# A change to a kernel

A Trainium2 kernel in raw Bass. Each change is traced through the code before it is run; then its result is given, and at the end why.

## The inputs

From the reference program:

~~~python
D_MODEL = 1024
BATCH = 1
SEQ = 256
DEPTH = 4
N_MIXERS = 3
N_GDN = (DEPTH + 2) // 3
N_SB = (DEPTH + 1) // 3
N_DSA = DEPTH // 3
D_FF = 2816
NORM_EPS = 1e-6
ROPE_THETA = 500000.0
Q_BLOCK = 128
GDN_HEADS = 8
GDN_HEAD_DIM = 128
GDN_DIM = GDN_HEADS * GDN_HEAD_DIM
GDN_CONV = 4
GDN_CHUNK = 64
GDN_IN = 4 * GDN_DIM + 2 * GDN_HEADS
SB_HEADS = 8
SB_HEAD_DIM = 128
SB_DIM = SB_HEADS * SB_HEAD_DIM
DSA_HEADS = 8
DSA_Q_RANK = 384
DSA_KV_RANK = 256
DSA_ROPE_DIM = 32
DSA_NOPE_DIM = 96
DSA_QK_DIM = DSA_ROPE_DIM + DSA_NOPE_DIM
DSA_V_DIM = 128
DSA_IDX_HEADS = 8
DSA_IDX_DIM = 64
DSA_TOPK_MAX = 256
DSA_IN = DSA_Q_RANK + DSA_KV_RANK + DSA_ROPE_DIM + DSA_IDX_DIM + DSA_IDX_HEADS
DEPTH_2 = 2
GRID_W = 64
CTX_LEN = 256
HEAD_DIM = 64
NA_HEADS = D_MODEL // 2 // HEAD_DIM
NA_WIN_ROWS = 8
NA_WIN_COLS = 16
DIFF_HEAD_DIM = 64
DIFF_V_DIM = 2 * DIFF_HEAD_DIM
DIFF_HEADS = D_MODEL // 2 // DIFF_V_DIM
NA_WIDTH = NA_HEADS * HEAD_DIM
DIFF_V_WIDTH = DIFF_HEADS * DIFF_V_DIM
def setup_inputs(seed=0):
    out = dict(first_inputs(seed))
    for name, value in second_inputs(seed + 1).items():
        if name != "x":
            out[name + "_2"] = value
    return out
def setup_inputs(seed=0):
    import zlib
    import numpy as np
    out = dict(_drawn_inputs(seed))
    spreads = {}
    factors = {'dsa_ckv_norm': 7.393, 'na_rpb_2': 5.021}
    for name, (base, spread) in spreads.items():
        noise = np.random.default_rng([zlib.crc32(name.encode()), seed]).standard_normal(out[name].shape)
        drawn = base * np.exp(spread * noise) if base else spread * noise
        out[name] = jnp.asarray(drawn.astype(out[name].dtype))
    for name, factor in factors.items():
        out[name] = (out[name] * factor).astype(out[name].dtype)
    return out
~~~

## The kernel

This version passes the check below. Parts that the changes do not touch are left out, as marked.

~~~python
from contextlib import ExitStack
import numpy as np
import concourse.bass as bass
from concourse import mybir
F32, F32R = mybir.dt.float32, mybir.dt.float32r
ALU, ACT, AX = mybir.AluOpType, mybir.ActivationFunctionType, mybir.AxisListType
P = 128
T = 256
D = 1024
KC = D // P
F = 2816
STEPS = F // 256
SLOTS = 3
PW = KC * 256
# ... lines 15 to 21 left out
def op_list():
    ops = []
    for i in range(4):
        ops.append(("ffn", f"ffn1_{i}", dict(x="x", a=f"ffn1_norm{i}")))
        ops.append((("gdn", "sb", "dsa")[i % 3], f"mix_{i}", dict(x="x", a=f"mix_norm{i}", j=i // 3)))
# ... lines 27 to 51 left out
UPDATES = ("ffn", "gdn", "sb", "dsa", "attn", "conv", "final")
H_COUNT = dict(ffn=8, final=0, mod=0, rows=0, gdn=16, sb=16, dsa=21, attn=24, conv=16)
NORMS = dict(ffn=1, final=1, mod=0, rows=0, gdn=1, sb=1, dsa=1, attn=2, conv=1)
# ... lines 55 to 65 left out
def gdn_uses():
    u = ["norm", "gates"] + [f"qkv{p}" for p in range(12)] + [f"z{p}" for p in range(4)] + ["cols"]
    for half in range(2):
# ... lines 69 to 73 left out
        for lv in range(len(LEVELS)):
            u += [f"X{half}{lv}{g}" for g in "AB"]
# ... lines 76 to 86 left out
def sb_uses():
    u = ["norm"] + [f"qk{p}" for p in range(8)] + [f"v{p}" for p in range(4)]
# ... lines 89 to 93 left out
MIXER_USES["sb"], PIECES_OF["sb"] = sb_uses, sb_pieces
TOPK = min(256, T // 4)
BLK = T + P
def dsa_uses():
    u = ["norm", "p0", "p1", "p2", "p3", "n1", "n2", "kr", "wt", "qi0", "qi1", "ri0", "ri1", "q0", "q1", "q2", "q3"]
# ... lines 99 to 110 left out
def attn_uses():
    u = ["norm_c"] + CTX_PROJ[:4] + ["norm"] + CTX_PROJ[4:] + LAT_PROJ[:10] + ["rq0", "rq1"] + LAT_PROJ[10:] + ["rk0", "rk1"]
# ... lines 113 to 122 left out
def conv_uses():
    return ["norm"] + [f"{n}{p}" for p in range(4) for n in ("cg", "hh", "bg")]
# ... lines 125 to 144 left out
CONST_WIDTHS = dict(ident=P, ones=P, half_ones=P, suffix=P, causal=P, strict=P, levels=(len(LEVELS) + 1) * P,
# ... lines 146 to 151 left out
def bank_uses(kind):
    if kind == "ffn":
        return ["norm"] + [f"{n}{s}" for s in range(STEPS) for n in ("gate", "up")]
    if kind == "final":
        return ["norm"]
# ... lines 157 to 161 left out
PIECES = dict(ffn=3 * STEPS, final=0, mod=0, rows=0, gdn=21, sb=16, dsa=13, attn=24, conv=16)
def schedule(ops):
    ns = u = 0
    starts, use = [], {}
    for kind, name, _ in ops:
        starts.append(dict(ns=ns, u=u))
        for label in bank_uses(kind):
# ... lines 169 to 171 left out
    return starts, use, dict(ns=ns, u=u)
class Chain:
    def __init__(self, eng, sem):
        self.eng, self.sem, self.n, self.at = eng, sem, 0, lambda c: c
    def mark(self, ins):
        ins.then_inc(self.sem, 1)
        self.n += 1
    def wait(self):
        self.eng.wait_ge(self.sem, self.at(self.n))
# ... lines 181 to 183 left out
def build(nc, wts, vec_d, const_d, x_d, c_d, bias_d, mods_d, out, ops):
    starts, use, total = schedule(ops)
    with ExitStack() as ctx:
        def sb(name, shape, dt=F32):
            return ctx.enter_context(nc.sbuf_tensor(name, shape, dt))
        def sem(name):
            return ctx.enter_context(nc.semaphore(name))
        raw = sb("raw", [P, SLOTS, PW])
        w_hi = sb("w_hi", [P, SLOTS, PW], F32R)
        w_lo = sb("w_lo", [P, SLOTS, PW], F32R)
        x = sb("x", [P, KC, T])
        c = sb("c", [P, KC, T])
        h = sb("h", [P, KC, T])
        h_hi = sb("h_hi", [P, KC, T], F32R)
        h_lo = sb("h_lo", [P, KC, T], F32R)
        hid_hi = sb("hid_hi", [P, 2, NB], F32R)
        hid_lo = sb("hid_lo", [P, 2, NB], F32R)
        vec = sb("vec", [P, NCOL])
# ... lines 202 to 207 stand in the diff
        silu_cc = sb("silu_cc", [P, KC, 2])
        small = sb("small", [P, 64])
        sq = h
        def col(name, k=0, n=1):
            at = COL[name][0] + k
            return vec[:, at:at + n]
        def cst(name, a=0, b=None):
            at, w = CONST[name]
            return const[:, at + a:at + (w if b is None else b)]
        def area(at, *shape):
            n = int(np.prod(shape))
            v = arena[:, at:at + n]
            if len(shape) == 1:
                return v
# ... lines 222 to 245 left out
        f_sq, f_rr = area(5120, 4 * T), area(6144, 4 * T)
        sq_late = area(3072 + 4 * PW, KC, T)
        m_raw, m_prod = area(3072, 2, PW), area(3072 + 2 * PW, 2, PW)
        m_rows = c[:].rearrange("p (w a) b -> p w (a b)", w=2)
        n_bias = c
        landed = [sem(f"landed{i}") for i in range(SLOTS)]
        loaded = sem("loaded")
        hi_ready = sem("hi_ready")
        lo_ready = sem("lo_ready")
        w_used = sem("w_used")
        filled = sem("filled")
        taken = sem("taken")
        acc_full = sem("acc_full")
        x_new = sem("x_new")
        c_new = sem("c_new")
# ... lines 261 to 266 stand in the diff
        e_ready = sem("e_ready")
        hid_hi_ready = sem("hid_hi_ready")
        hid_lo_ready = sem("hid_lo_ready")
        mod_landed = [sem(f"mod_landed{q}") for q in range(2)]
        mod_products = sem("mod_products")
        mod_sums = sem("mod_sums")
        silu_c = sem("silu_c")
        silu_e = sem("silu_e")
        stored = sem("stored")
        act_steps = sem("act_steps")
        dve_steps = sem("dve_steps")
        named = {}
        def stage(name):
            if name not in named:
                named[name] = sem(name)
            return named[name]
        def before(i, what):
            if what == "h":
                return sum(H_COUNT[k] for k, _, _ in ops[:i])
            if what == "norm":
                return sum(norms(k) for k, _, _ in ops[:i])
            if what == "ffn":
                return sum(k == "ffn" for k, _, _ in ops[:i])
            if what == "x":
                return 8 * sum(k in UPDATES and p.get("x") == "x" for k, _, p in ops[:i])
            if what == "c":
                return 8 * sum(k in UPDATES and p.get("x") == "c" for k, _, p in ops[:i])
            if what == "gdn_ops":
                return sum(k == "gdn" for k, _, _ in ops[:i])
            if what in PIECES:
                return sum(k == what for k, _, _ in ops[:i])
            raise KeyError(what)
        def mods_before(i):
            return sum(len(mod_jobs(name)) for _, name, _ in ops[:i] if name in MOD_OPS)
        def h_writes(h0):
            return h0 - KC * sum(k in ("sb", "dsa", "attn") and before(i + 1, "h") <= h0 for i, (k, _, _) in enumerate(ops))
# ... lines 303 to 311 left out
        def wait_full(eng, name, label):
            kind, number = full_by[name, label]
            eng.wait_ge(w_used if kind == "piece" else filled, number + 1)
        full_by, fills_so_far = {}, 0
        for (name, label), u in use.items():
# ... lines 317 to 358 left out
        def _(pe):
# ... lines 360 to 371 left out
            def across(ns, o, h_at=None, at=static, kc=KC, k=0, ku=0):
                pe.wait_ge(lo_ready, at(ns + 1, k))
                for q in range(kc):
                    if h_at is not None:
                        pe.wait_ge(h_lo_ready, h_at + q + 1)
                    for b in range(2):
                        m = products(o[:, b * T:(b + 1) * T], slab(ns % SLOTS, q * 256 + b * P),
                                     (h_hi[:, q, :], h_lo[:, q, :]), q == 0 and b == 0, q == kc - 1)
                return m.then_inc(w_used, 1)
            def along(ns, o, kc=KC):
                pe.wait_ge(lo_ready, ns + 1)
                for q in range(kc):
                    for t in range(2):
                        s = ns % SLOTS
                        m = products(o[:, t * 256:(t + 1) * 256],
# ... lines 387 to 400 stand in the diff
                q = step % 2
                for m in range(KC):
                    for j in range(2):
                        o = acc[:, m // 2, (m % 2) * T:(m % 2 + 1) * T]
                        mm = products(o, slab(ns % SLOTS, j * D + m * P),
                                      (hid_hi[:, q, j * T:(j + 1) * T], hid_lo[:, q, j * T:(j + 1) * T]),
                                      first and j == 0 and m % 2 == 0, last and j == 1)
                    if last and m % 2 == 1 and m < KC - 1:
                        mm.then_inc(acc_full, 1)
                mm.then_inc(w_used, 1)
            def ffn(i, name, prm):
                s = starts[i]
                ns, u0 = s["ns"], s["u"] + 1
                hid0 = STEPS * before(i, "ffn")
# ... lines 415 to 421 stand in the diff
                across(ns + 1, bank(u0 + 1))
                if before(i, "x"):
                    pe.wait_ge(x_new, before(i, "x"))
                if before(i, "c"):
                    pe.wait_ge(c_new, before(i, "c"))
                def step(st, at, first=False):
                    q = ns + 2 + 3 * (st - 1)
                    across(q, bank(u0 + 2 * st, at, 4), at=at, k=6)
                    across(q + 1, bank(u0 + 2 * st + 1, at, 4), at=at, k=6)
                    down(q + 2, hid0 + st - 1, at, 6, 2, first=first)
                step(1, static, first=True)
                step(2, static)
                with pe.Fori(0, (STEPS - 3) // 2) as r:
                    for st in (3, 4):
                        step(st, lambda a, k: r * k + a)
# ... lines 437 to 439 left out
            def rows(i, name, prm):
                pe.wait_ge(silu_c, 1)
                for r in range(4):
                    o, w = bank(use[name, f"row{r}"]), r // 2
                    for q in range(4):
                        v = silu_cc[:, 4 * (r % 2) + q, w:w + 1].to_broadcast([P, P])
                        m = nc.tensor.matmul(o[:, q * P:(q + 1) * P], v, cst("ident"), start=True, stop=True)
                    m.then_inc(filled, 1)
            def mod(i, name, prm):
                pass
            def final(i, name, prm):
                norm_sum(i, name)
# ... lines 452 to 457 left out
            def gdn(i, name, prm):
# ... lines 459 to 461 left out
                norm_sum(i, name)
# ... lines 463 to 471 left out
                for t in range(2):
                    m = tr(o[:, 40 * t:40 * t + 40], g_rows[:, t * P:(t + 1) * P], cst("ident")[0:40, 0:40])
                m.then_inc(filled, 1)
                def sums(n):
                    pe.wait_ge(stage("gdn_sq"), 8 * g + n + 1)
                    mm(put(f"ss{n}"), cst("ones"), h[:, 2 * (n % 2):2 * (n % 2) + 2, :], start=True, stop=True).then_inc(filled, 1)
                for half in range(2):
                    heads = range(half * HALF, half * HALF + HALF)
                    sums(heads[0])
                    for n in heads:
                        o = put(f"rows{n}")
                        for r in range(2):
                            pick = cst("ident", 32 * r + n, 32 * r + n + 1)[0:40, :].to_broadcast([40, P])
                            m = mm(o[:, r * T:(r + 1) * T], pick, g_rows, start=True, stop=True)
                        m.then_inc(filled, 1)
# ... lines 487 to 492 left out
                        m.then_inc(filled, 1)
# ... lines 494 to 496 left out
                        for j, a in enumerate((g_v[:, n, 0:P], g_v[:, n, P:T], g_k[:, n, 0:P])):
                            m = tr(o[:, j * P:(j + 1) * P], a, cst("ident"))
                        m.then_inc(filled, 1)
# ... lines 500 to 502 left out
                    for a, grp in enumerate("AB"):
                        o = put(f"vt{half}{grp}")
                        for b in range(4):
                            m = tr(o[:, b * P:(b + 1) * P], g_u[:, 4 * a + b, :], cst("ident"))
                        m.then_inc(filled, 1)
                    for lv in range(nl):
                        pe.wait_ge(stage("gdn_lts"), nl * k + lv + 1)
                        for a, grp in enumerate("AB"):
                            o = put(f"X{half}{lv}{grp}")
# ... lines 512 to 514 left out
                            m.then_inc(filled, 1)
                        for a, grp in enumerate("AB"):
                            held(f"X{half}{lv}{grp}")
                            for label, lh, rh in (("Y", g_u, g_xs), ("YT", g_xs, g_u)):
                                if label == "YT" or lv < nl - 1:
# ... lines 520 to 522 left out
                                    m.then_inc(filled, 1)
# ... lines 524 to 527 left out
                    m.then_inc(filled, 1)
# ... lines 529 to 532 left out
                    m.then_inc(filled, 1)
# ... lines 534 to 537 left out
                    m.then_inc(filled, 1)
# ... lines 539 to 542 left out
                    m.then_inc(filled, 1)
                    held(f"u1_{half}")
                    for j in range(2):
# ... lines 546 to 551 left out
                        m.then_inc(filled, 1)
                    for j in range(2):
                        pe.wait_ge(stage("gdn_osq"), 2 * k + j + 1)
                        mm(put(f"os{half}{j}"), cst("ones"), g_lts[:, j, 0:4, :].rearrange("p a b -> p (a b)"), start=True, stop=True).then_inc(filled, 1)
# ... lines 556 to 559 left out
            def sb(i, name, prm):
                ns, h0, e = starts[i]["ns"], before(i, "h"), HEADS * before(i, "sb")
                put = lambda label: bank(use[name, label])
                mm = nc.tensor.matmul
                norm_sum(i, name)
                for p in range(8):
                    across(ns + p, put(f"qk{p}"), h_at=h0 if p == 0 else None)
                for p in range(4):
                    along(ns + 8 + p, put(f"v{p}"))
                pe.wait_ge(taken, use[name, "v3"] + 1)
                for n in range(HEADS + 2):
                    if n < HEADS:
                        o = put(f"z{n}")
                        mm(o[:, 0:T], s_k[:, n, 0:P], s_q[:, n, :], start=True, stop=True)
                        mm(o[:, T:T + P], s_k[:, n, P:T], s_q[:, n, P:T], start=True, stop=True).then_inc(filled, 1)
                    if 1 <= n <= HEADS:
                        o, sp = put(f"s{n - 1}"), s_sp[:, (n - 1) % 2, :]
                        pe.wait_ge(taken, use[name, f"z{n - 1}"] + 1)
                        mm(o[:, T:T + P], cst("suffix"), sp[:, T:T + P], start=True, stop=True)
                        mm(o[:, 0:T], cst("suffix"), sp[:, 0:T], start=True, stop=False, skip_group_check=True)
                        mm(o[:, P:T], cst("ones"), sp[:, T:T + P], start=False, stop=True, skip_group_check=True).then_inc(filled, 1)
                    if n >= 2:
                        pe.wait_ge(stage("sb_att"), e + n - 1)
                        weigh_values(put(f"o{n - 2}"), s_v, n - 2, s_att[:, (n - 2) % 3, :]).then_inc(filled, 1)
                out_proj(i, ns + 12, h0 + 8)
            def dsa(i, name, prm):
# ... lines 586 to 589 left out
                norm_sum(i, name)
# ... lines 591 to 594 left out
                for k in range(3):
                    mm(o[:, 0:T], cst("ones"), h[:, k, :], start=(k == 0), stop=(k == 2))
                for k in range(3, 5):
                    m = mm(o[:, T:NB], cst("ones"), h[:, k, :], start=(k == 3), stop=(k == 4))
                m.then_inc(filled, 1)
                mm(put("n2")[:, 0:T], cst("half_ones"), h[:, 6, :], start=True, stop=True).then_inc(filled, 1)
                pe.wait_ge(stage("dsa_ki"), 1)
                o = put("kr")
                mm(o[:, 0:T], cst("rope_q"), d_c[:, 5, :], start=True, stop=True)
                mm(o[:, T:NB], cst("rope_i"), d_c[:, 6, :], start=True, stop=True).then_inc(filled, 1)
                o = put("wt")
                for t in range(2):
                    m = tr(o[:, t * P:(t + 1) * P], d_c[:, 7, t * P:(t + 1) * P], cst("ident"))
                m.then_inc(filled, 1)
                def grouped(ns, kc, k0, width, labels, h_at=None, along_=False):
                    pe.wait_ge(lo_ready, ns + 1)
                    s = ns % SLOTS
                    for gi, label in enumerate(labels):
                        o = put(label)
                        for q in range(kc):
                            if h_at is not None:
# ... lines 616 to 624 left out
                        m.then_inc(w_used if gi == len(labels) - 1 else filled, 1)
                grouped(ns + 4, 3, 0, 512, ["qi0", "qi1"], h_at=h0 + 8)
                for p in range(2):
                    held(f"qi{p}")
                    mm(put(f"ri{p}"), cst("rope_i"), d_qi[:, 2 * p:2 * p + 2, :], start=True, stop=True).then_inc(filled, 1)
# ... lines 630 to 632 left out
                for n in range(HEADS):
# ... lines 634 to 636 left out
                    mm(o[:, P:BLK], q[:, P:T], k, start=True, stop=True).then_inc(filled, 1)
# ... lines 638 to 640 left out
                for p in range(4):
                    mm(put(f"rq{p}"), cst("rope_q"), d_q[:, 2 * p:2 * p + 2, :], start=True, stop=True).then_inc(filled, 1)
                pe.wait_ge(stage("dsa_rot"), 7)
                for n in range(HEADS + 2):
                    if n < HEADS:
                        o = put(f"a{n}")
                        mm(o[:, 0:P], d_q[:, n, 0:P], d_k[:, n, 0:P], start=True, stop=True)
                        mm(o[:, P:BLK], d_q[:, n, P:T], d_k[:, n, :], start=True, stop=True).then_inc(filled, 1)
                    if 1 <= n <= HEADS:
                        pe.wait_ge(stage("dsa_p"), n)
                        o = put(f"t{n - 1}")
                        for b in range(3):
                            m = tr(o[:, b * P:(b + 1) * P], d_p[:, (n - 1) % 3, b * P:(b + 1) * P], cst("ident"))
                        m.then_inc(filled, 1)
                    if n >= 2:
                        held(f"t{n - 2}")
                        weigh_values(put(f"o{n - 2}"), d_v, n - 2, d_pt[:, (n - 2) % 2, :]).then_inc(filled, 1)
                out_proj(i, ns + 9, h0 + 13)
            def attn(i, name, prm):
# ... lines 660 to 668 left out
                norm_sum(i, name, "norm_c")
                for q, label in enumerate(CTX_PROJ):
                    if q == 4:
                        norm_sum(i, name, "norm", 1)
                    project(q, label, h0 if q == 0 else None)
                for q, label in enumerate(LAT_PROJ):
                    project(8 + q, label, h0 + 8 if q == 0 else None)
                    if label == "kb1":
                        held("qb1")
                        for p in range(2):
                            mm(put(f"rq{p}"), cst("rope_d"), f_q[:, 2 * p:2 * p + 2, :], start=True, stop=True).then_inc(filled, 1)
                for p in range(2):
                    mm(put(f"rk{p}"), cst("rope_d"), f_k[:, 2 * p:2 * p + 2, 0:T], start=True, stop=True).then_inc(filled, 1)
                pe.wait_ge(stage("at_rot"), 4)
                held("rk1")
                for n in range(len(UNITS) + 2):
                    if n < NDIFF:
                        _, hd, t = UNITS[n]
                        for m, label in enumerate((f"s{n}", f"r{n}")):
                            r = slice(64 * m, 64 * m + 64)
                            mm(put(label), f_q[r, hd, t * P:(t + 1) * P], f_k[r, hd, :], start=True, stop=True).then_inc(filled, 1)
                    elif n < len(UNITS):
# ... lines 691 to 695 left out
                        mm(o[:, 0:T], cst("ident"), b, start=False, stop=True, skip_group_check=True).then_inc(filled, 1)
                    if 1 <= n <= len(UNITS):
                        pe.wait_ge(stage("at_p"), n)
                        o = put(f"t{n - 1}")
                        for b in range(4):
                            m = tr(o[:, b * P:(b + 1) * P], a_p[:, (n - 1) % 3, b * P:(b + 1) * P], cst("ident"))
                        m.then_inc(filled, 1)
                    if n >= 2:
# ... lines 704 to 712 left out
                        m.then_inc(filled, 1)
                    if n == SUBLN:
                        pe.wait_ge(stage("at_sq"), 1)
                        for g in range(2):
                            mm(put(f"dn{g}"), cst("ones"), f_sq[:, g * NB:(g + 1) * NB], start=True, stop=True).then_inc(filled, 1)
                out_proj(i, ns + 20, h0 + 16)
            def conv(i, name, prm):
                ns, h0 = starts[i]["ns"], before(i, "h")
                norm_sum(i, name)
# ... lines 722 to 726 left out
            for i, (kind, name, prm) in enumerate(ops):
                dict(ffn=ffn, rows=rows, mod=mod, final=final, gdn=gdn, sb=sb, dsa=dsa, attn=attn, conv=conv
                     )[kind](i, name, prm)
        @block.scalar
        def _(act):
# ... lines 732 to 742 left out
            def split_to(ns):
                while done[0] <= min(ns, total["ns"] - 1):
                    hi(done[0])
                    done[0] += 1
# ... lines 747 to 749 left out
            def squares(i, nth=0, src=None):
                xs, ready, count = src or stream(i)
                q0 = before(i, "h")
                if q0 + nth:
                    act.wait_ge(h_lo_ready, q0 + KC * nth)
                if xs is c and not count:
                    act.wait_ge(c_loaded, 16)
                for m in range(KC // 2):
                    if count:
                        act.wait_ge(ready, count - KC + 2 * (m + 1))
                    fn(sq[:, 2 * m:2 * m + 2, :], xs[:, 2 * m:2 * m + 2, :], ACT.Square).then_inc(sq_ready, 1)
            def inverse_root(name, label, twice=False):
# ... lines 762 to 768 left out
                fn(rstd[:, 0:T], rstd[:, 0:T], ACT.Exp, scale=-0.5).then_inc(rstd_ready, 1)
# ... lines 770 to 781 left out
            def ffn(i, name, prm):
# ... lines 783 to 785 left out
                if late:
# ... lines 787 to 790 left out
                    for m in range(KC // 2):
# ... lines 792 to 794 left out
                        fn(sq_late[:, 2 * m:2 * m + 2, :], xs[:, 2 * m:2 * m + 2, :], ACT.Square).then_inc(sq_ready, 1)
                    inverse_root(name, "norm", twice=True)
                else:
# ... lines 798 to 800 left out
                    inverse_root(name, "norm")
# ... lines 802 to 854 left out
            def final(i, name, prm):
                split_to(starts[i]["ns"])
                squares(i)
                inverse_root(name, "norm")
            def gdn(i, name, prm):
# ... lines 860 to 866 left out
                inverse_root(name, "norm")
# ... lines 868 to 920 left out
                for half in range(2):
# ... lines 922 to 943 left out
                    for lv in range(len(LEVELS)):
                        for a, grp in enumerate("AB"):
                            copy_out(f"X{half}{lv}{grp}", g_xs[:, 4 * a:4 * a + 4, :])
# ... lines 947 to 964 left out
            def opening(i, name):
# ... lines 966 to 969 left out
                inverse_root(name, "norm")
                h_high(before(i, "h"))
                split_to(ns + 2)
            def sb(i, name, prm):
                ns, h0 = starts[i]["ns"], before(i, "h")
                opening(i, name)
                for p in range(12):
                    split_to(ns + 3 + p)
                for n in range(HEADS + 2):
                    if n < HEADS:
                        wait_full(act, name, f"z{n}")
                        if n >= 2:
                            act.wait_ge(taken, use[name, f"z{n - 2}"] + 1)
                        l = s_l[:, n % 2, :]
                        steps.link(fn(l, wrk[:, use[name, f"z{n}"] % BANKS, 0:T + P], ACT.Abs))
                        steps.link(fn(l, l, ACT.Exp, scale=-1.0))
                        fn(l, l, ACT.Ln, bias=1.0).then_inc(stage("sb_l"), 1)
                    if 1 <= n <= HEADS:
                        act.wait_ge(taken, use[name, f"s{n - 1}"] + 1)
                        a = s_att[:, (n - 1) % 3, :]
                        fn(a, a, ACT.Exp).then_inc(stage("sb_exp"), 1)
                    if n >= 2:
                        act.wait_ge(taken, use[name, f"o{n - 2}"] + 1)
                        fn(h_hi[:, n - 2, :], h[:, n - 2, :], ACT.Copy).then_inc(h_hi_ready, 1)
                split_to(ns + 15)
# ... lines 995 to 1045 left out
            def attn(i, name, prm):
# ... lines 1047 to 1050 left out
                squares(i, src=(c, c_new, before(i, "c")))
# ... lines 1052 to 1055 left out
                squares(i, nth=1)
                split_to(ns + 5)
                inverse_root(name, "norm")
# ... lines 1059 to 1118 left out
            for i, (kind, name, prm) in enumerate(ops):
                if kind in ("gdn", "sb", "dsa") and mods_before(i):
                    act.wait_ge(mod_sums, mods_before(i))
                dict(ffn=ffn, rows=rows, mod=mod, final=final, gdn=gdn, sb=sb, dsa=dsa, attn=attn, conv=conv
                     )[kind](i, name, prm)
        @block.vector
        def _(dve):
            static = lambda a, k: a
            steps = Chain(dve, dve_steps)
            tt, ts, stt = nc.vector.tensor_tensor, nc.vector.tensor_scalar, nc.vector.scalar_tensor_tensor
            def lo(ns, at=static, k=0):
                dve.wait_ge(hi_ready, at(ns + 1, k))
                tt(w_lo[:, ns % SLOTS, :], raw[:, ns % SLOTS, :], w_hi[:, ns % SLOTS, :].bitcast(F32),
                   ALU.subtract).then_inc(lo_ready, 1)
            done = [0]
            def split_to(ns):
                while done[0] <= min(ns, total["ns"] - 1):
                    lo(done[0])
                    done[0] += 1
# ... lines 1138 to 1144 stand in the diff
                    dve.wait_ge(c_loaded, 16)
                dve.wait_ge(rstd_ready, before(i, "norm") + nth + 1)
                for k in range(KC + 2):
                    if k < KC:
                        a, b = scale_cols(prm, k)
                        m = stt(h[:, k, :], xs[:, k, :], a, rstd[:, 0:T], ALU.mult, ALU.mult)
                        if b is None:
                            m.then_inc(h_ready, 1)
                        else:
                            steps.mark(m)
                    if b is not None and 1 <= k <= KC:
                        dve.wait_ge(dve_steps, steps.n - (1 if k < KC else 0))
                        ts(h[:, k - 1, :], h[:, k - 1, :], scale_cols(prm, k - 1)[1], None, ALU.add).then_inc(h_ready, 1)
                    if k >= 2 and low:
                        h_low(h0, k - 2)
            def ffn(i, name, prm):
                ns, u0 = starts[i]["ns"], starts[i]["u"] + 1
                hid0 = STEPS * before(i, "ffn")
                late = "a" in prm
                if late:
                    xs, ready, count = stream(i)
                    h0 = before(i, "h")
                    for k in range(KC + 1):
                        if k < KC:
                            if count:
                                dve.wait_ge(ready, count - KC + k + 1)
# ... lines 1171 to 1176 stand in the diff
                    split_to(ns + 1)
                    normed(i, prm)
                    split_to(ns + 2)
                def gate(st, at):
                    ug = u0 + 2 * st
                    dve.wait_ge(w_used, at(ns + (2 + 3 * (st - 1) if st else 0) + 1, 6))
                    tt(hid_t[:, (hid0 + st) % 2, :], wrk[:, ug % BANKS, :], rstd[:], ALU.mult).then_inc(taken, 1)
                def gated(st, at):
                    q, ug = (hid0 + st) % 2, u0 + 2 * st
                    if late:
                        dve.wait_ge(e_ready, at(hid0 + st + 1, 2))
                        steps.link(tt(e_gate[:, q, :], e_gate[:, q, :], rstd[:], ALU.mult))
                    else:
                        dve.wait_ge(taken, at(ug + 1, 4))
                    dve.wait_ge(w_used, at(ns + (3 + 3 * (st - 1) if st else 1) + 1, 6))
# ... lines 1192 to 1222 left out
                for m in range(KC // 2):
# ... lines 1224 to 1227 left out
                    if "a" in prm:
                        v = xs[:, 2 * m:2 * m + 2, :].rearrange("p a b -> p (a b)")
                        stt(v, acc[:, m, :], 0.5, v, ALU.mult, ALU.add).then_inc(seen, 2)
                    else:
                        w, j = (0 if prm["x"] == "x" else 1), (3 * prm["s"] + 2) * KC + 2 * m
                        for b in range(2):
                            v = xs[:, 2 * m + b, :]
                            stt(v, acc[:, m, b * T:(b + 1) * T], der[:, prm["l"], w, j + b:j + b + 1], v,
                                ALU.mult, ALU.add).then_inc(seen, 1)
            def rows(i, name, prm):
                pass
            def mod(i, name, prm):
                dve.wait_ge(mod_sums, mods_before(i))
                parts = [(0, 0, 9 * KC), (0, 1, CTX_CHUNKS), (1, 0, 9 * KC)]
                for l, w, n in parts:
                    steps.mark(tt(der[:, l, w, 0:n], der[:, l, w, 0:n], col(f"mod_b{l}", 0, n), ALU.add))
                steps.wait()
                for l, w, n in parts:
                    for s in range(3):
                        j = 3 * s * KC
                        if j + 2 * KC <= n:
                            v = der[:, l, w, j + KC:j + 2 * KC]
                            steps.mark(stt(v, v, 1.0, col(f"norm_g{l}{s}", 0, KC), ALU.add, ALU.mult))
                        if s != 1 and j + 3 * KC <= n:
                            v = der[:, l, w, j + 2 * KC:j + 3 * KC]
                            steps.mark(ts(v, v, 0.5, None, ALU.mult))
# ... lines 1254 to 1259 stand in the diff
            def add_out(i, ns, gate=None):
                xs, seen = stream(i)[:2]
                for p in range(4):
                    split_to(ns + min(p + 2, 4))
                    dve.wait_ge(w_used, ns + p + 1)
                    if gate is None:
                        v = xs[:, 2 * p:2 * p + 2, :].rearrange("p a b -> p (a b)")
                        tt(v, acc[:, p, :], v, ALU.add).then_inc(seen, 2)
                    else:
                        for q in range(2):
                            v = xs[:, 2 * p + q, :]
                            stt(v, acc[:, p, q * T:(q + 1) * T], gate(2 * p + q), v, ALU.mult, ALU.add).then_inc(seen, 1)
            def gdn(i, name, prm):
                ns, g, j = starts[i]["ns"], before(i, "gdn_ops"), prm["j"]
# ... lines 1274 to 1283 left out
                steps.link(ts(rstd[32:40, 0:T], rstd[32:40, 0:T], 1.0, None, ALU.add))
                steps.mark(nc.vector.reciprocal(g_rows[32:40, :], rstd[32:40, 0:T]))
                steps.link(stt(rstd[0:8, 0:T], rstd[0:8, T:NB], 0.0, rstd[0:8, 0:T], ALU.max, ALU.add))
                steps.link(ts(rstd[0:8, 0:T], rstd[0:8, 0:T], small[0:8, 40:41], -1.0, ALU.mult, ALU.mult))
                for t in range(2):
                    s = slice(t * P, (t + 1) * P)
                    m = nc.vector.tensor_tensor_scan(g_rows[0:8, s], cst("ones")[0:8, :], rstd[0:8, s], 0.0, ALU.mult, ALU.add)
# ... lines 1291 to 1295 left out
                for p in range(12):
                    dve.wait_ge(stage("gdn_tap"), 12 * g + p + 1)
                    frees(f"qkv{p}")
                    for tap in (2, 1, 0):
                        s = 3 - tap
                        for b in range(2):
                            v = dst[p // 4][:, 2 * (p % 4) + b, :]
                            m = stt(v[:, s:T], bk(f"qkv{p}")[:, b * T:(b + 1) * T - s], wq(p, b, tap), v[:, s:T], ALU.mult, ALU.add)
# ... lines 1304 to 1324 left out
                for half in range(2):
                    k = 2 * g + half
                    heads = range(half * HALF, half * HALF + HALF)
                    for n in heads:
# ... lines 1329 to 1335 left out
                        steps.mark(tt(pair(brs), pair(rows[:, T:NB]), two(cst("strict")), ALU.mult))
# ... lines 1337 to 1342 left out
                        steps.link(tt(pair(ed), pair(ed), two(cst("causal")), ALU.mult))
# ... lines 1344 to 1358 left out
                    steps.link(tt(g_u, g_lt, cst("levels", 0, P).unsqueeze(1).to_broadcast([P, 8, P]), ALU.mult))
                    tt(g_u, cst("ident").unsqueeze(1).to_broadcast([P, 8, P]), g_u, ALU.subtract).then_inc(stage("gdn_u1"), 1)
# ... lines 1361 to 1372 left out
                    for b_ in range(HALF):
                        v = g_bv[:, 2 * b_ + 1, :]
                        m = stt(v, bk(l_)[:, b_ * P:(b_ + 1) * P], minus_beta_col(heads[b_], 1), v, ALU.mult, ALU.add)
# ... lines 1376 to 1396 left out
            def sb(i, name, prm):
                ns, h0, e = starts[i]["ns"], before(i, "h"), HEADS * before(i, "sb")
                split_to(ns + 1)
                normed(i, prm)
                split_to(ns + 2)
                bk = lambda label: wrk[:, use[name, label] % BANKS, :]
                for p in range(8):
                    wait_full(dve, name, f"qk{p}")
                    dst = (s_q, s_k)[p // 4][:, 2 * (p % 4):2 * (p % 4) + 2, :].rearrange("p a b -> p (a b)")
                    if p == 0:
                        dve.wait_ge(taken, use[name, "norm"] + 1)
                    ts(dst, bk(f"qk{p}"), HD ** -0.5 if p < 4 else 1.0, None, ALU.mult).then_inc(taken, 1)
                    split_to(ns + 3 + p)
                for p in range(4):
                    wait_full(dve, name, f"v{p}")
                    nc.vector.tensor_copy(s_v[:, :, p * 256:(p + 1) * 256], bk(f"v{p}").rearrange("p (a b) -> p a b", b=256)).then_inc(taken, 1)
                    split_to(ns + 11 + p)
                diag = lambda a: a.rearrange("p (a b) -> p a b", b=P)[:, 0:3:2, :]
                strict2 = cst("strict").unsqueeze(1).to_broadcast([P, 2, P])
                for n in range(HEADS + 2):
                    if n < HEADS:
                        z, sp, lb = bk(f"z{n}")[:, 0:T + P], s_sp[:, n % 2, :], s_att[:, n % 3, :]
                        dve.wait_ge(stage("sb_l"), e + n + 1)
                        steps.link(stt(sp, z, 0.0, s_l[:, n % 2, :], ALU.max, ALU.add))
                        tt(lb, z, sp, ALU.subtract).then_inc(dve_steps, 1)
                        steps.n += 1
                        steps.wait()
                        tt(diag(sp), diag(sp), strict2, ALU.mult).then_inc(taken, 1)
                    if 1 <= n <= HEADS:
                        wait_full(dve, name, f"s{n - 1}")
                        a = s_att[:, (n - 1) % 3, :]
                        tt(a, a, bk(f"s{n - 1}")[:, 0:T + P], ALU.subtract).then_inc(taken, 1)
                    if n >= 2:
                        wait_full(dve, name, f"o{n - 2}")
                        nc.vector.tensor_copy(h[:, n - 2, :], bk(f"o{n - 2}")[:, 0:T]).then_inc(taken, 1)
                    if 1 <= n <= HEADS:
                        dve.wait_ge(stage("sb_exp"), e + n)
                        tt(diag(a), diag(a), strict2, ALU.mult).then_inc(stage("sb_att"), 1)
                    if n >= 2:
                        h_low(h0 + 8, n - 2)
                add_out(i, ns + 12)
            def rotate(pairs, swapped, sin, cos, end, place=d_tmp):
# ... lines 1439 to 1449 left out
                for j in range(n):
                    m = tt(pairs[j], pairs[j], tmp[:, j, :], ALU.add)
# ... lines 1452 to 1454 left out
            def dsa(i, name, prm):
# ... lines 1456 to 1463 left out
                after("norm")
# ... lines 1465 to 1477 left out
                rotate([d_c[:, 5, :], d_c[:, 6, :]], bk("kr"), (cst("sin_q"), cst("sin_i")), (cst("cos_q"), cst("cos_i")),
# ... lines 1479 to 1485 left out
                for p in range(2):
# ... lines 1487 to 1489 left out
                    rotate([d_qi[:, 2 * p, :], d_qi[:, 2 * p + 1, :]], bk(f"ri{p}"), [cst("sin_i")] * 2, [cst("cos_i")] * 2,
# ... lines 1491 to 1497 left out
                for n in range(HEADS):
                    after(f"lg{n}")
                    for t, (a, b) in enumerate(((0, P), (P, BLK))):
# ... lines 1501 to 1503 left out
                        else:
                            if t == 0:
                                dve.wait_ge(stage("dsa_score"), n)
                            m = stt(d_score[:, a:b], d_t[:, n % 2, a:b], w_, d_score[:, a:b], ALU.mult, ALU.add)
# ... lines 1508 to 1511 left out
                for p in range(4):
                    full(f"k{p}")
                    kr = d_c[:, 5, :].unsqueeze(1).to_broadcast([P, 2, T])
                    tt(d_k[:, 2 * p:2 * p + 2, :], bk(f"k{p}").rearrange("p (a b) -> p a b", b=T), kr, ALU.add).then_inc(taken, 1)
# ... lines 1516 to 1519 left out
                for p in range(4):
                    full(f"rq{p}")
                    rotate([d_q[:, 2 * p, :], d_q[:, 2 * p + 1, :]], bk(f"rq{p}"), [cst("sin_q")] * 2, [cst("cos_q")] * 2,
# ... lines 1523 to 1526 left out
                seen = [cst("above", 0, P), cst("above", T, 2 * T)]
                cut = ((0, P), (P, BLK))
                for t, (a, b) in enumerate(cut):
                    steps.mark(ts(d_mask[:, a:b], seen[t], -1.0, 1e38, ALU.add, ALU.mult))
                    steps.mark(tt(d_score[:, a:b], d_score[:, a:b], seen[t], ALU.mult))
                steps.wait()
                steps.link(tt(d_score, d_score, d_mask, ALU.add))
# ... lines 1534 to 1544 left out
                steps.link(ts(d_mask, d_score, -1.0, 1e30, ALU.add, ALU.mult))
                for n in range(HEADS + 2):
                    if n < HEADS:
# ... lines 1548 to 1553 left out
                        tt(p_, bk(f"a{n}")[:, 0:BLK], d_mask, ALU.add).then_inc(taken, 1)
                        after(f"a{n}")
                        for t, (a, b) in enumerate(cut):
                            m = nc.vector.tensor_reduce(small[:, st + t:st + t + 1], p_[:, a:b], AX.X, ALU.max, negate=True)
# ... lines 1558 to 1575 left out
            def attn(i, name, prm):
# ... lines 1577 to 1582 left out
                normed(i, dict(prm, x="c"), src=(c,))
                split_to(ns + 2)
                lam = col("diff_lambda", 0, 256).rearrange("p (a b) -> p a b", b=64)
                prod = a_tmp[:, 0:P].rearrange("p (a b) -> p a b", b=64)
                steps.link(tt(prod, lam[:, 0:4:2, :], lam[:, 1:4:2, :], ALU.mult))
                nc.vector.tensor_reduce(small[:, 60:62], prod, AX.X, ALU.add).then_inc(stage("at_lam"), 1)
                def place(q, label):
                    full(label)
                    p = int(label[-1])
                    side = 1 if "c" in label else 0
                    if label[0] == "v":
                        v = n_v if label[1] == "a" else f_v
                        dst, src = v[:, 2 * side:2 * side + 2, p * 256:(p + 1) * 256], bk(label).rearrange("p (a b) -> p a b", b=256)
                    elif label[0] == "k":
                        dst, src = (n_k if label[1] == "a" else f_k)[:, 2 * p:2 * p + 2, side * T:(side + 1) * T], half(label)
                    else:
                        dst, src = (n_q if label[1] == "a" else f_q)[:, 2 * p:2 * p + 2, :], half(label)
                    dve.wait_ge(taken, use[name, label])
# ... lines 1601 to 1606 stand in the diff
                for k in range(KC):
                    h_low(h0 + 8, k)
                rot = lambda v, label: rotate([v(0), v(1)], bk(label), [cst("sin_d")] * 2, [cst("cos_d")] * 2,
                                              use[name, label] + 1, a_tmp).then_inc(stage("at_rot"), 1)
                for q, label in enumerate(LAT_PROJ):
                    place(8 + q, label)
                    if label == "kb1":
                        for p in range(2):
                            full(f"rq{p}")
                            rot(lambda k: f_q[:, 2 * p + k, :], f"rq{p}")
                            dve.wait_ge(stage("at_rot"), p + 1)
                for p in range(2):
                    full(f"rk{p}")
                    rot(lambda k: f_k[:, 2 * p + k, 0:T], f"rk{p}")
                    dve.wait_ge(stage("at_rot"), p + 3)
                dve.wait_ge(stage("at_lam_e"), 1)
                steps.link(tt(small[:, 59:60], small[:, 63:64], small[:, 62:63], ALU.subtract))
                steps.mark(ts(small[:, 59:60], small[:, 59:60], -0.2, None, ALU.add))
                steps.link(ts(small[:, 58:59], col("diff_subln_g"), 1.0 - 0.2, None, ALU.mult))
                split_to(ns + 22)
                for n in range(len(UNITS) + 2):
                    st = 32 + 8 * (n % 2)
                    two = n < NDIFF
                    if n < len(UNITS):
                        for m, label in enumerate([f"s{n}"] + [f"r{n}"] * two):
                            full(label)
                            mx = nc.vector.tensor_reduce(small[:, st + m:st + m + 1], bk(label), AX.X, ALU.max, negate=True)
# ... lines 1634 to 1643 left out
                    if n < len(UNITS):
# ... lines 1645 to 1647 left out
                        if two:
                            steps.mark(tt(small[:, st + 6:st + 7], small[:, st + 5:st + 6], small[:, 59:60], ALU.mult))
                            steps.link(ts(p_, p_, small[:, st + 4:st + 5], None, ALU.mult))
                            stt(p_, a_p1[:, n % 2, :], small[:, st + 6:st + 7], p_, ALU.mult, ALU.add).then_inc(stage("at_p"), 1)
# ... lines 1652 to 1662 left out
            def conv(i, name, prm):
# ... lines 1664 to 1669 left out
                for p in range(4):
# ... lines 1671 to 1675 left out
                    for t, (a, b) in ((1, (0, 0)), (0, (1, 0)), (2, (0, 1))):
                        for k in range(2):
                            src, dst = u[:, k, b:T - a], v_v[:, k, a:T - b]
                            if t == 1:
                                steps.mark(ts(dst, src, tap(t, 2 * p + k), None, ALU.mult))
                            else:
                                dve.wait_ge(dve_steps, steps.n - 1)
                                steps.mark(stt(dst, src, tap(t, 2 * p + k), dst, ALU.mult, ALU.add))
# ... lines 1684 to 1697 left out
            steps.link(ts(e, e, 1.0, None, ALU.add))
            steps.link(nc.vector.reciprocal(e, e))
            tt(silu_cc[:].rearrange("p a b -> p (a b)"), e, col("c", 0, 2 * KC), ALU.mult).then_inc(silu_c, 1)
            for i, (kind, name, prm) in enumerate(ops):
                if kind in ("gdn", "sb", "dsa") and mods_before(i):
                    dve.wait_ge(mod_sums, mods_before(i))
                dict(ffn=ffn, rows=rows, mod=mod, final=final, gdn=gdn, sb=sb, dsa=dsa, attn=attn, conv=conv
                     )[kind](i, name, prm)
        @block.gpsimd
        def _(pool):
            def gdn(i, name, prm):
                g = before(i, "gdn_ops")
                for half in range(2):
                    k = 2 * g + half
                    pool.wait_ge(stage("gdn_u1"), k + 1)
                    for lv in range(len(LEVELS)):
                        if lv >= 2:
                            u = use[name, f"X{half}{lv - 2}B"]
                            wait_full(pool, name, f"X{half}{lv - 2}B")
                        nc.gpsimd.tensor_tensor(g_lts[:, lv % 2], g_lt, cst("levels", (lv + 1) * P, (lv + 2) * P).unsqueeze(1).to_broadcast([P, 8, P]),
# ... lines 1718 to 1739 left out
            def attn(i, name, prm):
                came = [sem(f"bias_landed{q}") for q in range(4)]
# ... lines 1742 to 1748 left out
                for n in range(HEADS):
                    pool.wait_ge(came[n % 4], 16 * (n // 4 + 1))
                    b = n_bias[:, 2 * (n % 4):2 * (n % 4) + 2, :]
                    mask = cst("na_mask")[:, 0:T].unsqueeze(1).to_broadcast([P, 2, T])
                    nc.gpsimd.tensor_tensor(b, b, mask, ALU.add).then_inc(stage("at_bias"), 1)
# ... lines 1754 to 1779 left out
def constants():
# ... lines 1781 to 1783 left out
    a["ones"] = np.ones((P, P))
# ... lines 1785 to 1790 left out
    def rope(pairs, ang):
        swap, cos, sin = np.zeros((P, P)), np.ones((P, T)), np.zeros((P, T))
# ... lines 1793 to 1881 left out
MIXER_WEIGHTS["sb"] = lambda prm, a: [pieces(a["sb_w_in"][prm["j"]]), pieces(a["sb_w_out"][prm["j"]])]
# ... lines 1883 to 1912 left out
~~~

## The check

Each version is built for the chip and then run in the instruction-level simulator with its race detector on. The run must end, and the outputs must be finite and agree with the reference within bounds. A version can fail by a data race, a semaphore race, a deadlock, NaN or inf, wrong values, a read of memory that it has not written, or a refusal by the build. The simulator fills memory that was never written with NaN and refuses most reads of bytes that still belong to an earlier tile.

## Change 1, to the kernel above

~~~diff
--- before.py
+++ after.py
@@ -202,6 +202,7 @@
         const = sb("const", [P, NCONST])
         der = sb("der", [P, 2, 2, 9 * KC])
         rstd = sb("rstd", [P, NB])
+        sq_sum = sb("sq_sum", [P, T])
         arena = sb("arena", [P, ARENA])
         wrk = ctx.enter_context(nc.psum_tensor("wrk", [P, BANKS, NB], F32))
         acc = ctx.enter_context(nc.psum_tensor("acc", [P, BANKS, NB], F32))
@@ -261,6 +262,7 @@
         c_loaded = sem("c_loaded")
         sq_ready = sem("sq_ready")
         rstd_ready = sem("rstd_ready")
+        sq_summed = sem("sq_summed")
         h_ready = sem("h_ready")
         h_hi_ready = sem("h_hi_ready")
         h_lo_ready = sem("h_lo_ready")
@@ -387,14 +389,10 @@
                                      (h_hi[:, q, t * P:(t + 1) * P], h_lo[:, q, t * P:(t + 1) * P]),
                                      slab(s, q * 256, 256), q == 0 and t == 0, q == kc - 1)
                 return m.then_inc(w_used, 1)
-            def norm_sum(i, name, label="norm", nth=0, sq=sq):
+            def norm_sum(i, name, label="norm", nth=0):
                 o = bank(use[name, label])
-                sq0 = 4 * (before(i, "norm") + nth)
-                for k in range(KC):
-                    if k % 2 == 0:
-                        pe.wait_ge(sq_ready, sq0 + k // 2 + 1)
-                    m = nc.tensor.matmul(o[:, 0:T], cst("ones"), sq[:, k, :], start=(k == 0), stop=(k == KC - 1))
-                m.then_inc(filled, 1)
+                pe.wait_ge(sq_summed, before(i, "norm") + nth + 1)
+                nc.tensor.matmul(o[:, 0:T], cst("ones"), sq_sum[:], start=True, stop=True).then_inc(filled, 1)
             def down(ns, step, at=static, k=0, kh=0, first=False, last=False):
                 pe.wait_ge(lo_ready, at(ns + 1, k))
                 pe.wait_ge(hid_lo_ready, at(step + 1, kh))
@@ -415,7 +413,7 @@
                 h0 = before(i, "h")
                 if "a" in prm:
                     across(ns, bank(u0), h_at=h0)
-                    norm_sum(i, name, sq=sq_late)
+                    norm_sum(i, name)
                 else:
                     norm_sum(i, name)
                     across(ns, bank(u0), h_at=h0)
@@ -1138,7 +1136,17 @@
             def h_low(h0, k):
                 dve.wait_ge(h_hi_ready, h0 + k + 1)
                 tt(h_lo[:, k, :], h[:, k, :], h_hi[:, k, :].bitcast(F32), ALU.subtract).then_inc(h_lo_ready, 1)
+            def sum_squares(i, nth=0, src=None):
+                n = before(i, "norm") + nth
+                dve.wait_ge(sq_ready, 4 * n + 4)
+                if n:
+                    dve.wait_ge(rstd_ready, n)
+                v = sq if src is None else src
+                nc.vector.tensor_reduce(sq_sum[:], v[:].rearrange("p k t -> p t k") if v is sq else v.rearrange("p k t -> p t k"),
+                                        AX.X, ALU.add).then_inc(sq_summed, 1)
             def normed(i, prm, nth=0, src=None, low=True):
+                if nth == 0:
+                    sum_squares(i)
                 xs = (src or stream(i))[0]
                 h0 = before(i, "h") + 8 * nth
                 if xs is c:
@@ -1171,6 +1179,8 @@
                             ts(h[:, k, :], xs[:, k, :], scale_cols(prm, k)[0], None, ALU.mult).then_inc(h_ready, 1)
                         if k:
                             h_low(h0, k - 1)
+                    split_to(ns + 1)
+                    sum_squares(i, src=sq_late)
                     split_to(ns + 2)
                     dve.wait_ge(rstd_ready, before(i, "norm") + 1)
                 else:
@@ -1254,6 +1264,7 @@
                 steps.wait()
             def final(i, name, prm):
                 xs, seen, count = stream(i)
+                sum_squares(i)
                 dve.wait_ge(rstd_ready, before(i, "norm") + 1)
                 for k in range(KC):
                     stt(xs[:, k, :], xs[:, k, :], scale_cols(prm, k)[0], rstd[:, 0:T], ALU.mult, ALU.mult).then_inc(seen, 1)
@@ -1601,6 +1612,8 @@
                     ts(dst, src, 0.125 if label[0] == "q" else 1.0, None, ALU.mult).then_inc(taken, 1)
                     split_to(ns + q + 3)
                 for q, label in enumerate(CTX_PROJ):
+                    if q == 3:
+                        sum_squares(i, 1)
                     if q == 5:
                         normed(i, prm, nth=1, low=False)
                     place(q, label)
~~~

### Trace

1. The hunks in order:
 - `sq_sum` [P, T] F32 is added to SBUF (1024 bytes per partition).
 - Semaphore `sq_summed` is added.
 - PE `norm_sum`: eight accumulating matmuls over `sq[:, k, :]`, with four `sq_ready` waits, become one wait on `sq_summed` and one matmul over `sq_sum`. The `sq` argument goes.
 - PE `ffn`: the call loses `sq=sq_late`.
 - DVE: new `sum_squares`, which waits on `sq_ready` and `rstd_ready`, reads `sq` (that is, `h`) or `sq_late`, writes `sq_sum` and raises `sq_summed`. `normed` calls it when `nth == 0`.
 - DVE late `ffn`: adds `split_to(ns + 1)` and `sum_squares(i, src=sq_late)` before `split_to(ns + 2)`.
 - DVE `final`: adds `sum_squares(i)`.
 - DVE `attn`: adds `sum_squares(i, 1)` at `q == 3`.

2. Space and names. One KiB of growth is small, and the widths `NCOL`, `NCONST` and `ARENA` are in left-out lines, so no total can be formed. `sq = h` and `sq_late` belong to `build`, so the closure on the vector engine sees them. `sq_sum` has one writer, the `tensor_reduce`, and one reader, the matmul. Each read is behind `pe.wait_ge(sq_summed, before(i, "norm") + nth + 1)`.

3. Operand of the reduce. `v[:].rearrange("p k t -> p t k")` on `h` gives [128, 256, 8], with steps 1 and 256 inside the partition. Dim 0 is still one row per partition, which the Trainium skill's SBUF page requires. `AX.X` reduces the innermost 8 and leaves [128, 256], the shape of `sq_sum[:]`. The same rank drop is in `tensor_reduce(small[:, 60:62], prod, AX.X, ALU.add)`. For `sq_late`, `area(..., KC, T)` has three dims already. Everything is F32 in SBUF. Legal.

4. Value. Before: the sum over k of ones.T @ sq[k]. After: ones.T @ (sum over k of sq[k]), the same sum in another order, with eight fp32 additions on the vector engine. `a["ones"] = np.ones((P, P))`, so no scale is folded per k. `start=True, stop=True` on `o[:, 0:T]` overwrites the region, and the bank comes through the same `bank(use[name, label])`, still called first. Only rounding changes.

5. Counts. `squares` raises `sq_ready` once in each of its `KC // 2` = 4 trips, and the late branch does likewise. For norm number n, `4 * n + 4` is the full set. First norm, n = 0: wait for 4, no `rstd_ready` wait, `sq_summed` becomes 1, PE waits for 1. Norm n = 3: wait for 16, then `rstd_ready` 3, and `sq_summed` becomes 4 for PE's wait of 4. The last norm, in `final`, has the same form with n = `before(i, "norm")`. Each norm raises `sq_summed` exactly once, from one engine, so the threshold cannot be met by another increment.

6. Could the next reduce overwrite `sq_sum` while the previous matmul reads it? `dve.wait_ge(rstd_ready, n)` needs norms 0 to n-1 to have their inverse roots. `inverse_root` takes the bank after its matmul's `filled`; the wait itself is in left-out lines, but the root needs that sum. The increment is attached to the matmul, so it marks completion. With `twice=True`, the late `ffn` already waits for `before(i, "norm") + 1`, one increment per norm. Closed by the `rstd_ready` wait.

7. Does moving the reader of `h` from PE to DVE lose an order? In `normed`, the reduce reads `h`, and the first `stt(h[:, k, :], ...)` comes after `dve.wait_ge(rstd_ready, before(i, "norm") + nth + 1)`. That value follows the matmul, which follows `sq_summed`, which is the reduce's own completion. The WAR is ordered across the round trip, not by queue order alone. ACT's next write of `h` by `squares` waits on `h_lo_ready`, later still. For `sq_late`, ACT's next write follows its own inverse root, hence the reduce. PE's removed `sq_ready` waits are covered transitively: `sq_summed` is raised only after DVE saw all four squares.

8. `attn`, second norm. Is there a cycle at `q == 3`? Before it, `place(2, ...)` ends in `split_to(ns + 5)`, which waits for ACT's `hi(ns + 5)`. ACT runs `squares(i, nth=1)` and then `split_to(ns + 5)`. So either ACT has split ns+5 after the squares, or an earlier split is in the left-out 1052-1055; in both cases those squares wait only on `h_lo_ready` at `q0 + KC`, which `normed` (with `low=True`) has supplied. The reduce then needs `rstd_ready` at `before + 1`, already waited for in the first `normed`. PE asks for this sum at `q == 4`, after projections 0 to 3; DVE gives it before `place(3)`, with no wait on project 4. At `q == 5`, `normed(..., nth=1)` skips `sum_squares`, so there is no double increment. No cycle.

9. Bytes there: at `q == 3` `h` holds the second squares. The first `h_low` readings are finished by the `h_lo_ready` wait in `squares`. Nothing on DVE writes `h` in `place(3)` or `place(4)`: its destinations are q, k and v arrays. Closed.

10. Late `ffn`. DVE finishes `h_low` for k = 0 to 7, then `split_to(ns + 1)`, then the reduce. PE runs `across(ns, ...)`, needing `lo_ready` ns+1 and `h_lo`, both from earlier DVE work, then waits on `sq_summed`. The question is whether ACT splits ns+1 before its inverse root. If not, DVE would wait for ACT, ACT for PE and PE for DVE. The ACT lines 783-790 are left out. The printed analogues: `attn` splits ahead with `split_to(ns + 5)` before `inverse_root`, and DVE in `sb` runs `split_to(ns + 1)` before a `normed` that waits for the root. The latter does not prove the late branch. The old late code needed ns+2 before waiting for the root, but had no PE dependence on DVE after it. The printed code leaves this point open; the reduce sits ahead of the ns+2 split, so only the ns+1 split is at stake.

11. Other callers. `sb`, the non-late `ffn` and `attn`'s first norm go through `normed`; `final` calls directly. For `gdn`, `dsa` and `conv` the DVE `normed` call falls in left-out lines. Their PE side uses the common `norm_sum`. In these the reduce stands where DVE was about to block on `rstd_ready` anyway, and it waits only for squares that the old PE wait needed too. In `final`, ACT runs `split_to(starts[i]["ns"])`, `squares(i)`, then the root, and the DVE reduce comes before its root wait. No new cycle.

12. Weighing. Values, counts, WAR on `sq_sum` and `h`, and the `attn` placement all close on printed lines. The riskiest new access is the reuse of `sq_sum` by successive norms, closed by `dve.wait_ge(rstd_ready, n)`. The remaining doubt is a deadlock through the late `ffn` split order on ACT in left-out lines; nothing printed shows it. The forecast is a pass.

Verdict before the run: it passes the check (chance of passing: 82 in 100).

### Result

The version passed the check. It also gave the right result on a Trainium2 chip.

## Why change 1 passed

A near version deadlocked:

~~~text
DeadlockException: Deadlock detected!
simulate(): machine quiescent with 10 timeline(s) still parked — deadlock:
  Core 0: DVE waits for ACT, ACT waits for PE, PE waits for DVE.
  The program has branches, so an instruction said to be still to come may never run.
  Core 0: DVE is stuck at I-25744 (TensorTensor, kernel.py:1129): hi_ready (Sem104) is 407 and must be >= 408. ACT I-21421 (Activation, kernel.py:734) would add 1, but comes 4 instructions after I-21415, where ACT is stuck; 78 more instructions would add to it.
[cut]
~~~

From that version to this one:

~~~diff
--- before.py
+++ after.py
@@ -1146,5 +1146,6 @@
                                         AX.X, ALU.add).then_inc(sq_summed, 1)
             def normed(i, prm, nth=0, src=None, low=True):
-                sum_squares(i, nth)
+                if nth == 0:
+                    sum_squares(i)
                 xs = (src or stream(i))[0]
                 h0 = before(i, "h") + 8 * nth
@@ -1612,4 +1613,6 @@
                     split_to(ns + q + 3)
                 for q, label in enumerate(CTX_PROJ):
+                    if q == 3:
+                        sum_squares(i, 1)
                     if q == 5:
                         normed(i, prm, nth=1, low=False)
~~~

The tightest place is the second norm in `attn`. On ACT the printed order is `squares(i, nth=1)`, `split_to(ns + 5)`, then `inverse_root(name, "norm")`. The root needs PE's norm sum, and PE's `norm_sum` now waits on `sq_summed`, which only DVE raises. So until DVE has done its reduce, ACT cannot get past the root to `hi(ns + 6)`.

DVE's `place(q, label)` ends in `split_to(ns + q + 3)`. After `place(2)` it has reached ns + 5, exactly what ACT supplies before the root. The line `if q == 3:` runs `sum_squares(i, 1)` there, before `place(3)` asks for ns + 6.

The near version reduced inside `normed` at `q == 5`, after `place(3)` and its `split_to(ns + 6)`. Its message fits: DVE is stuck in the `hi_ready` wait of `lo`, one short (407, needs 408), with ACT waiting for PE and PE for DVE. The message names no op, but the two versions differ only in where the second norm's reduce is issued, so the missing increment is the split of ns + 6. The `if nth == 0:` guard keeps the second reduce from being issued again.

The rule comes from the code's order of waits and from the message: a new cross-engine producer must come before any wait that its consumer's result releases.

The trace in hindsight. Step 8 decided it, pairing DVE's `split_to(ns + 5)` with ACT's before the root, though it never named `place(3)`'s ns + 6 as the limit.

Step 8 is false in "those squares wait only on `h_lo_ready`": `squares` also has `act.wait_ge(ready, count - KC + 2 * (m + 1))` when `count` is nonzero. Step 11 is false in the same way in "it waits only for squares": `sum_squares` also has `dve.wait_ge(rstd_ready, n)` when `n` is nonzero. Step 4 miscounts in "eight fp32 additions": eight terms take seven.

Step 12 ranked reuse of `sq_sum` as riskiest; the near run points to the `attn` placement.

Step 10 rested on the left-out ACT lines of the late `ffn`; the pass settles that doubt about ns + 1 for this program. Steps 6, 9 and 11 also leaned on left-out lines: the root's wait, the places of the q, k and v arrays, and the other mixers. So step 12's "all close on printed lines" is too strong for the WAR on `sq_sum`.

To carry over. When a reduction moves to an engine that also prepares weight slabs, compare the last slab that engine awaits before the reduction with the last slab its supplier prepares before waiting for the reduction's result.
